# A change to a kernel

A Trainium2 kernel in raw Bass. Each change is traced through the code before it is run; then its result is given, and at the end why.

## The inputs

From the reference program:

~~~python
D_MODEL = 2048
BATCH = 1
SEQ = 256
DEPTH = 1
D_MIX = D_MODEL
D_POOL = D_MIX // 2
POOL_WINDOWS = (2, 4, 8, 16)
N_POOL_GROUPS = len(POOL_WINDOWS)
POOL_GROUP = D_POOL // N_POOL_GROUPS
D_ATTN = D_MIX - D_POOL
HEAD_DIM = 128
N_HEADS = D_ATTN // HEAD_DIM
IDX_HEADS = 16
IDX_DIM = 64
TOPK_MAX = 256
Q_BLOCK = 128
D_FF = 5632
CONV_WIDTH = 3
EPS = 1e-6
D_IN = D_POOL + 3 * D_ATTN + IDX_HEADS * IDX_DIM + IDX_DIM + IDX_HEADS
MOBA_HEADS = 8
MOBA_HEAD_DIM = 128
MOBA_WIDTH = MOBA_HEADS * MOBA_HEAD_DIM
MOBA_BLOCK = 256
MOBA_TOPK = 3
MOBA_Q_CHUNK = 64
PARTIAL_ROPE_DIM = MOBA_HEAD_DIM // 4
MLA_HEADS = 8
MLA_NOPE_DIM = 128
MLA_ROPE_DIM = 64
MLA_V_DIM = 128
MLA_Q_RANK = 512
MLA_KV_RANK = 256
MLA_WIDTH = MLA_HEADS * MLA_V_DIM
MLA_Q_BLOCK = 128
ROPE_THETA = 500000.0
D_FF_2 = -(-8 * D_MODEL // (3 * 256)) * 256
N_BRANCHES = 2
IN_SIZES = (MOBA_WIDTH, MOBA_WIDTH, MOBA_WIDTH, MLA_Q_RANK, MLA_KV_RANK, MLA_ROPE_DIM, N_BRANCHES * D_MODEL)
def setup_inputs(seed=0):
    out = dict(first_inputs(seed))
    for name, value in second_inputs(seed + 1).items():
        if name != "x":
            out[name + "_2"] = value
    return out
def setup_inputs(seed=0):
    import zlib
    import numpy as np
    out = dict(_drawn_inputs(seed))
    spreads = {}
    factors = {'pool_scale': 4.567,
     'q_norm_g': 8.0,
     'k_norm_g': 8.0,
     'ffn_norm_g': 3.956,
     'conv_b': 7.842,
     'attn_norm_2': 8.0,
     'q_norm_2': 8.0,
     'kv_norm_2': 8.0,
     'ffn_norm_2': 4.745,
     'final_norm_2': 2.813}
    for name, (base, spread) in spreads.items():
        noise = np.random.default_rng([zlib.crc32(name.encode()), seed]).standard_normal(out[name].shape)
        drawn = base * np.exp(spread * noise) if base else spread * noise
        out[name] = jnp.asarray(drawn.astype(out[name].dtype))
    for name, factor in factors.items():
        out[name] = (out[name] * factor).astype(out[name].dtype)
    return out
~~~

## The kernel

This version passes the check below. Parts that the changes do not touch are left out, as marked.

~~~python
import concourse.bass as bass
from concourse import mybir
from contextlib import ExitStack
import math
import numpy as np
F32 = mybir.dt.float32
F32R = mybir.dt.float32r
I32 = mybir.dt.int32
ALU = mybir.AluOpType
ACT = mybir.ActivationFunctionType
AX = mybir.AxisListType
P = 128
S = 256
NT = S // P
D = 2048
KT = D // P
CW = 512
KC = 2
RING = 4
LEAD = 3
DFF = 5632
FT = DFF // P
PAIRS = DFF // CW
HD = 128
NH = 8
TOPK = 64
IDX_HEADS, IDX_DIM = 16, 64
WINDOWS = (2, 4, 8, 16)
ROPE_A, ROPE_B = 32, 64
EPS = 1e-6
FMIN = -3.4028234663852886e38
ROPE_THETA = 500000.0
ROUND = 1.5 * 2.0 ** 23
TWO_PI = (6.28125, 1.93500518798828125e-3, 3.019915981956753e-07)
BIG = 3.3e38
KEYS = P + S
G_ATTN1, G_FFN1, G_ATTN2, G_FFN2, G_POOL, G_CQ, G_CKV, G_Q, G_K = 0, 16, 32, 48, 64, 72, 76, 78, 79
G_ROWS = 80
CONV_COL = G_ROWS
CT = 2 * DFF // P
def rel_unit(u):
    return (0, 8 * u, 8, P) if u < 2 else (1, 4 * (u - 2), 4, S)
def plan():
    groups, first, at = [], [], {}
    def group(*g):
        first.append(first[-1] + len(groups[-1][3]) if groups else 0)
        groups.append(g)
        return first[-1] + len(g[3])
    def put(n, *step):
        at.setdefault(n, []).append(step)
    whole = list(range(KT // KC))
# ... lines 52 to 69 left out
    def attend(a, which, pair):
        put(a, "scores", which, pair)
        put(a + 1, "mask", which)
        put(a + 2, "exp", which)
        put(a + 3, "norm", which)
        put(a + 4, "turn_p", which)
        put(a + 5, "copy_p", which)
        put(a + 6, "pv", which, pair)
        put(a + 7, "split_y", which, pair)
    def residual(n, g, b, gain):
        put(b, "res", g, n)
        put(b + 1, "square", g, n)
        if gain is not None:
# ... lines 83 to 95 stand in the diff
        for name, col in (("q1", 1024), ("k1", 2048), ("v1", 3072)):
            b = group("w_in", col + CW * half, CW, whole, "x")
            copy_out(b, "v" if name == "v1" else "stage", name, half)
            if name == "q1" and half == 0:
                for r in range(TOPK // 8):
# ... lines 101 to 107 stand in the diff
        put(b + 1, "pool_d", n, len(groups) - 1); put(b + 2, "copy_d", n)
        put(b + 3, "pool_y", n); put(b + 4, "split_pool", n)
    for n in range(4):
        b = group("w_out", CW * n, CW, [0, 1, 4, 5, 6, 7, 2, 3] if n == 0 else whole, "y")
        residual(n, len(groups) - 1, b, G_FFN1)
    up1 = b
# ... lines 114 to 119 stand in the diff
    b = group("w_in_2", 3072, 512, whole, "x")
    put(b, "evac", "stage", len(groups) - 1); put(b + 1, "lat_square", "cq", len(groups) - 1)
# ... lines 122 to 128 left out
    for name, col in (("qa", 0), ("ka", 1024), ("va", 2048)):
# ... lines 130 to 135 left out
    for name, col in (("qa", 0), ("ka", 1024), ("va", 2048)):
# ... lines 137 to 167 left out
        self.now, self.i, self.per = 0, None, 0
    def value(self, more=0):
# ... lines 170 to 175 left out
def two_layer_kernel(nc, a, out):
    groups, first, at, up1, up2, n_end = plan()
    G_UP1 = first.index(up1)
    G_UP2 = first.index(up2)
# ... lines 180 to 182 left out
    with ctx:
        def sb(name, shape, dt=F32, c=ctx):
            return c.enter_context(nc.sbuf_tensor(name, shape, dt))
        def sem(name):
            return ctx.enter_context(nc.semaphore(name))
        x = sb("x_res", [P, NT, D])
        xT_hi, xT_lo = sb("xT_hi", [P, KT, S], F32R), sb("xT_lo", [P, KT, S], F32R)
# ... lines 190 to 196 stand in the diff
        gqk = sb("gqk", [P, 1])
        cos, sin = sb("cos", [P, NT, 48]), sb("sin", [P, NT, 48])
        sumsq, meansq, rstd = sb("sumsq", [P, NT, 4]), sb("meansq", [P, NT]), sb("rstd", [P, NT])
        pos_i, pos_f = sb("pos_i", [P, NT], I32), sb("pos_f", [P, NT])
# ... lines 201 to 205 left out
        with ExitStack() as r:
            y_hi, y_lo = sb("y_hi", [P, KT, S], F32R, r), sb("y_lo", [P, KT, S], F32R, r)
            with ExitStack() as q:
# ... lines 209 to 212 left out
                pool_w = sb("pool_w", [P, 4, 2, S], F32, q)
                kiT = sb("kiT", [P, S], F32, q)
                kdup = sb("kdup", [P, NT, P], F32, q)
                widx = sb("widx", [P, NT, IDX_HEADS], F32, q)
# ... lines 217 to 241 left out
                rtmp = sb("rtmp", [P, 2, CW], F32, q)
# ... lines 243 to 261 stand in the diff
        heads_mean, heads_rstd, heads_scaled, roped = sem("heads_mean"), sem("heads_rstd"), sem("heads_scaled"), sem("roped")
        rel_full, rel_done, isc_added = sem("rel_full"), sem("rel_done"), sem("isc_added")
        scores_full, scores_masked, exp_done, p_ready = sem("scores_full"), sem("scores_masked"), sem("exp_done"), sem("p_ready")
        lat_squared, lat_mean, lat_rstd = sem("lat_squared"), sem("lat_mean"), sem("lat_rstd")
        gates_open, mixed, kr_zeroed = sem("gates_open"), sem("mixed"), sem("kr_zeroed")
# ... lines 267 to 272 stand in the diff
            if name == "w_uq_2":
# ... lines 274 to 279 left out
        def with_loop(eng, counts, body, per):
# ... lines 281 to 288 left out
            for k, c in counts.items():
                c.now, c.i, c.per = start[k] + per[k] * (PAIRS - 1), None, 0
# ... lines 291 to 298 stand in the diff
                slot = chunk.now % RING
                views = weight_view(name, col, width, c)
                for k, v in enumerate(views):
# ... lines 302 to 306 left out
                    sp.dma_start(d, v).then_inc(w_loaded[slot], 16)
# ... lines 308 to 313 left out
            while g < len(groups):
# ... lines 315 to 317 left out
                elif g == G_UP2:
                    with_loop(sp, {"chunk": chunk}, lambda j: pair(j, "w_gate_2", 0, "w_up_2", 0), {"chunk": 16})
                    g += 2 * PAIRS
# ... lines 321 to 353 stand in the diff
                ins.then_inc(pool_step, 1)
            def power(n):
# ... lines 356 to 370 stand in the diff
                pool.wait_ge(lat_mean, n_lat[0])
                pool.tensor_tensor(lrstd[:, k], lmean[:, k], minus_half[:, 0:NT], ALU.pow).then_inc(lat_rstd, 1)
            def on_rope(kind, g):
                pool.wait_ge(acc_taken[g % 2], 2 * (g // 2 + 1))
                pool.wait_ge(tables, 2)
                for t in range(NT):
                    st = stage[:, g % 2, t]
                    if kind == "a":
                        half, nh = ROPE_A // 2, 4
                        src = st.rearrange("p (h e) -> p h e", e=HD)[:, :, 0:ROPE_A]
                        f0 = 0
                    else:
                        half, nh = ROPE_B // 2, (1 if kind == "kr" else NH)
                        src = (st[:, 256:320] if kind == "kr" else st).rearrange("p (h e) -> p h e", e=ROPE_B)
# ... lines 385 to 403 left out
                    else:
                        step(pool.tensor_tensor(x1, tmp[0], tmp[1], ALU.subtract))
                        step(pool.tensor_tensor(x2, tmp[2], tmp[3], ALU.add))
# ... lines 407 to 413 stand in the diff
                        pool.wait_ge(rel_full, 6)
                        pool.dma_start(pool_w[:], a["pool_w"].rearrange("w (k p) d -> p w k d", p=P)).then_inc(pool_loaded, 16)
# ... lines 416 to 418 left out
        def _(pe):
            chunk, group, splits, copies = Count(), Count(), Count(), Count()
            rels, atts, convs, pvs, lats = Count(), Count(), Count(), [0], []
            roped_n, scaled_n = [0], [0]
            free = {}
            def wait_bank(*banks):
                for b in banks:
                    if b in free:
                        pe.wait_ge(*free[b])
            def turn(bank, pos, src, part=P):
                return pe.transpose(T[bank][:, pos:pos + part], src, ident[0:part, 0:part])
# ... lines 430 to 453 left out
            def stream(g, width, ks, kind, need=None, steps=None, table=True):
                if g is None or g >= 2:
                    pe.wait_ge(acc_taken[group.now % 2], 2 * group.turns(2))
                for c, kc in enumerate(ks):
                    if need and c in need:
                        pe.wait_ge(*need[c])
                    pe.wait_ge(w_split_lo, chunk.value(1))
# ... lines 461 to 465 left out
                    if table:
                        run(chunk.now - 1)
# ... lines 468 to 476 stand in the diff
                free[0] = (copy_done, copies.now)
            def four(bank, pick, done, n):
# ... lines 479 to 482 left out
            def turn_copy(name, g):
# ... lines 484 to 544 left out
            def on_pv(which, pair):
# ... lines 546 to 552 left out
                last.then_inc(split_full, 1)
# ... lines 554 to 559 stand in the diff
                    o, w = T[cc // 2][:, (cc % 2) * S:(cc % 2 + 1) * S], 2 * n + cc // 2
# ... lines 561 to 567 left out
            def on_pool_y(n):
                wait_bank(2, 3)
                pe.wait_ge(copy_done, copies.now)
                pe.wait_ge(pool_loaded, 16)
# ... lines 572 to 600 left out
            def on_turn_kr():
# ... lines 602 to 605 left out
                turn(0, P, krd[:, 1]).then_inc(copy_full, 1)
                copies.now += 1
                free[0] = (copy_done, copies.now)
            def on_turn_kn(k, g):
                wait_bank(0)
                pe.wait_ge(acc_taken[g % 2], 2 * (g // 2 + 1))
                four(0, lambda cc, t: stage[:, g % 2, t, 2 * cc * P:(2 * cc + 1) * P], copy_full, 1)
# ... lines 613 to 619 stand in the diff
            def run(n):
# ... lines 621 to 635 stand in the diff
                splits.now += 1
                free[b] = (split_lo, splits.now)
# ... lines 638 to 640 left out
            def taken_before(par):
                pe.wait_ge(acc_taken[par], 2 * group.turns(2, -1) + 2)
            def turn_conv(par, banks, first=False):
# ... lines 644 to 646 left out
                else:
                    pe.wait_ge(conv_done, convs.value())
# ... lines 649 to 704 left out
        def _(act):
# ... lines 706 to 708 left out
            def split(name, width):
                slot = chunk.now % RING
                loads[slot].now += 2 if name == "w_uq_2" else 1
                act.wait_ge(w_loaded[slot], loads[slot].sixteens())
                if chunk.per or chunk.now >= RING:
                    act.wait_ge(w_used, chunk.value(1 - RING))
                act.activation(w_hi[:, slot, :, 0:width], w_raw[:, slot, :, 0:width], ACT.Copy).then_inc(w_split_hi, 1)
                chunk.now += 1
# ... lines 717 to 720 left out
            def on_evac(kind, g, *dest):
# ... lines 722 to 726 left out
                for t in range(NT):
                    scale = rstd[:, t:t + 1]
                    if name in ("w_uq_2", "w_ukv_2"):
                        k = 0 if name == "w_uq_2" else 1
                        scale = lrstd[:, k, t:t + 1]
                    src = acc[g % 2][t][:, 0:width]
# ... lines 733 to 740 left out
                    if kind == "ukv":
# ... lines 742 to 744 left out
                        src = src.rearrange("p (h a e) -> p h a e", h=2, a=2)[:, :, 0]
                    act.activation(o, src, ACT.Copy, scale=scale).then_inc(acc_taken[g % 2], 1)
            def copied(out_, bank, width=CW, scale=1.0):
                copies.now += 1
                act.wait_ge(copy_full, copies.now)
                act.activation(out_, T[bank][:, 0:width], ACT.Copy, scale=scale).then_inc(copy_done, 1)
# ... lines 751 to 757 stand in the diff
                    scale = {"k1": gqk[:], "qa": HD ** -0.5, "qn": (HD + ROPE_B) ** -0.5, "qr": (HD + ROPE_B) ** -0.5}.get(name, 1.0)
                    o = dest[:, k * half + 2 * b:k * half + 2 * b + 2].rearrange("p a b -> p (a b)")
                    copied(o, b, CW, scale)
            def on_relu(u):
# ... lines 762 to 766 left out
                act.activation(rel[:, CW:2 * CW], T[3][:], ACT.Relu).then_inc(rel_done, 1)
# ... lines 768 to 790 left out
            def high(outs, bank, gain=None):
# ... lines 792 to 794 left out
                for k, o in enumerate(outs):
                    w = CW // n
                    scale = 1.0 if gain is None else cols[:, gain + k:gain + k + 1]
# ... lines 798 to 809 left out
            def on_split_lat(kind):
                o, gain = (cqT, G_CQ) if kind == "cq" else (ckvT, G_CKV)
                for b in range(2 if kind == "cq" else 1):
                    high([o[:, 0, 2 * b], o[:, 0, 2 * b + 1]], b, gain + 2 * b)
# ... lines 814 to 835 stand in the diff
                v = gate[:, n].rearrange("p a b c -> p (a b c)")
                act.activation(v, v, ACT.Sigmoid).then_inc(gates_open, 1)
            mine = {"evac": on_evac, "copy_ki": on_copy_ki, "copy2": on_copy2, "relu": on_relu, "exp": on_exp,
# ... lines 839 to 865 stand in the diff
                for t in range(NT):
# ... lines 867 to 872 stand in the diff
                    last = act.activation(dest[:, 2 * (bank % 2) + cc], T[bank][:, cc * S:(cc + 1) * S], ACT.Identity,
                                          scale=cols[:, bass.ds(j * 4 + (k + 2 * CT), 1)],
                                          bias=cols[:, bass.ds(j * 4 + (k + 3 * CT), 1)])
# ... lines 876 to 891 stand in the diff
                    splits.now += 1
                    act.wait_ge(split_full, splits.value())
                    act.activation(f_hi[:, bass.ds(j * 4 + 2 * b, 2)].rearrange("p a b -> p (a b)"), T[b][:], ACT.Copy).then_inc(split_hi, 1)
            def feed_forward(layer, g0):
                par = g0 % 2
# ... lines 897 to 924 left out
            while g < len(groups):
# ... lines 926 to 937 left out
                steps = {}
# ... lines 939 to 944 stand in the diff
            step_n, splits, convs, seeds, hiddens, silus = Count(), Count(), Count(), Count(), Count(), Count()
            takens = [Count(), Count()]
            n_rstd, n_squared, n_att, n_rel, n_lat, n_heads, n_scaled = [0], [0], [0], [0], [0], [0], [0]
            def link(ins):
                ins.then_inc(dve_step, 1)
                step_n.now += 1
            def linked():
                dve.wait_ge(dve_step, step_n.value())
            def split(width):
                slot = chunk.now % RING
                chunk.now += 1
                dve.wait_ge(w_split_hi, chunk.value())
                dve.tensor_tensor(w_lo[:, slot, :, 0:width], w_raw[:, slot, :, 0:width],
                                  w_hi[:, slot, :, 0:width].bitcast(F32), ALU.subtract).then_inc(w_split_lo, 1)
            def finished(g):
                dve.wait_ge(w_used, first[g] + len(groups[g][3]))
# ... lines 961 to 971 stand in the diff
                    st = stage[:, g % 2, t]
# ... lines 973 to 978 left out
                mul, add = (1.0, HD * EPS) if name == "q1" else (1.0 / HD, EPS)
                dve.tensor_scalar(hmean[:], hsum[:], mul, add, ALU.mult, ALU.add).then_inc(heads_mean, 1)
# ... lines 981 to 987 left out
            def on_isc(u):
# ... lines 989 to 992 left out
                for k in range(nh):
# ... lines 994 to 1000 left out
                    link(last)
                linked()
# ... lines 1003 to 1008 stand in the diff
                spans = ((0, P), (P, KEYS))
# ... lines 1010 to 1068 left out
            def on_split_lat(kind):
                o, gain = (cqT, G_CQ) if kind == "cq" else (ckvT, G_CKV)
# ... lines 1071 to 1076 left out
            def on_res(g, n):
                finished(g)
                for t in range(NT):
                    v = x[:, t, n * CW:(n + 1) * CW]
                    dve.tensor_tensor(v, acc[g % 2][t][:], v, ALU.add).then_inc(acc_taken[g % 2], 1)
            def mean(sums):
                dve.wait_ge(squared, sums)
# ... lines 1084 to 1089 stand in the diff
            def on_lat_rstd(kind):
                n_squared[0] += 2
                dve.wait_ge(squared, n_squared[0])
                k = ("cq", "ckv").index(kind)
                dve.tensor_scalar(lmean[:, k], lsum[:, k], 1.0 / (512, 256)[k], EPS, ALU.mult, ALU.add).then_inc(lat_mean, 1)
            def on_turn_kr():
                dve.memset(krT[:], 0.0).then_inc(kr_zeroed, 1)
            def on_mix_a(n, g):
                finished(g)
                dve.wait_ge(gates_open, n + 1)
                for t in range(NT):
                    v = gate[:, n, 0, t]
                    last = dve.tensor_tensor(v, acc[g % 2][t][:], v, ALU.mult)
                    last.then_inc(acc_taken[g % 2], 1)
            def on_mix_b(n, g):
                finished(g)
                for t in range(NT):
                    v = gate[:, n, 1, t]
                    dve.tensor_tensor(v, acc[g % 2][t][:], v, ALU.mult).then_inc(acc_taken[g % 2], 1)
                dve.wait_ge(acc_taken[g % 2], 2 * (g // 2 + 1))
                for t in range(NT):
                    last = dve.tensor_tensor(stage[:, 0, t], gate[:, n, 0, t], gate[:, n, 1, t], ALU.add)
                last.then_inc(mixed, 1)
# ... lines 1113 to 1119 stand in the diff
                        mine[step_](*args)
            dve.memset(minus_half[:], -0.5).then_inc(consts_set, 1)
# ... lines 1122 to 1149 stand in the diff
                for tap, back in ((1, 1), (0, 2)):
# ... lines 1151 to 1161 left out
            def multiply():
# ... lines 1163 to 1178 stand in the diff
                last.then_inc(acc_taken[par], 1)
                takens[par].now += 2
            def product_low(j):
                for b in range(2):
                    splits.now += 1
                    dve.wait_ge(split_hi, splits.value())
                    v = bass.ds(j * 4 + 2 * b, 2)
                    dve.tensor_tensor(f_lo[:, v].rearrange("p a b -> p (a b)"), T[b][:],
                                      f_hi[:, v].rearrange("p a b -> p (a b)").bitcast(F32), ALU.subtract).then_inc(split_lo, 1)
            def feed_forward(layer, g0):
                par = g0 % 2
# ... lines 1190 to 1227 left out
                g += 1
# ... lines 1229 to 1244 stand in the diff
    pool = np.zeros((P, 4, KEYS), np.float32)
    for w, window in enumerate(WINDOWS):
        inside = (t[:, None] <= t[None, :]) & (t[:, None] > t[None, :] - window)
        m = inside / np.minimum(t + 1, window)[None, :] - np.eye(S)
        pool[:, w, 0:S], pool[:, w, S:] = m[0:P], m[P:, P:]
    freq = np.concatenate([ROPE_THETA ** (-np.arange(0, d, 2) / d) for d in (ROPE_A, ROPE_B)])
    return {"c_ident": np.eye(P, dtype=np.float32),
            "c_causal": np.ascontiguousarray(np.concatenate([causal[0:P, 0:P], causal[P:, :]], axis=1)),
            "c_pool": pool, "c_freq": np.ascontiguousarray(np.broadcast_to(freq.astype(np.float32), (P, 48)))}
def kernel(**inputs):
    import concourse.bacc as bacc
# ... lines 1256 to 1262 stand in the diff
        views[name] = view[0] if name in _LAYER else view
# ... lines 1264 to 1267 left out
~~~

## The check

Each version is built for the chip and then run in the instruction-level simulator with its race detector on. The run must end, and the outputs must be finite and agree with the reference within bounds. A version can fail by a data race, a semaphore race, a deadlock, NaN or inf, wrong values, a read of memory that it has not written, or a refusal by the build. The simulator fills memory that was never written with NaN and refuses most reads of bytes that still belong to an earlier tile.

## Change 1, to the kernel above

~~~diff
--- before.py
+++ after.py
@@ -83,13 +83,20 @@
             put(b + 1, "turn_x", n, g)
             put(b + 2, "split_x", n, gain, 0)
             put(b + 3, "split_x", n, gain, 1)
+        else:
+            put(b + 2 if n == 3 else b + 3, "times_gain", n)
         if n == 3:
-            put(b + 3, "rstd")
-    b = group("w_in", 5120, 80, whole, "x")
-    put(b, "evac_kw", 0); put(b + 1, "turn_ki"); put(b + 2, "copy_ki")
+            put(b + (3 if gain is not None else 1), "rstd")
+    for n in range(4):
+        put(n, "square0", n)
+    put(4, "rstd0")
+    put(5, "turn_taps"); put(6, "copy_taps")
     for n in range(2):
         b = group("w_in", 4096 + CW * n, CW, whole, "x")
         copy_out(b, "stage", "qi", n)
+        if n == 0:
+            b = group("w_in", 5120, 80, whole, "x")
+            put(b, "evac_kw", len(groups) - 1); put(b + 1, "turn_ki", len(groups) - 1); put(b + 2, "copy_ki")
     for u in range(6):
         put(27 + 2 * u, "rel", u); put(28 + 2 * u, "relu", u); put(28 + 2 * u, "isc", u)
     for half in range(2):
@@ -101,7 +108,7 @@
                     put(b + 8 + r, "topk", r)
                 put(b + 16, "select")
     attend(50, "one", 0); attend(58, "one", 1)
-    attend(73, "one", 2); attend(81, "one", 3)
+    attend(70, "one", 2); attend(78, "one", 3)
     for n in range(2):
         b = group("w_in", CW * n, CW, whole, "x")
         put(b, "evac", "stage", len(groups) - 1)
@@ -114,6 +121,7 @@
     for j in range(PAIRS):
         group("w_up", CW * j, CW, whole, "x")
         b = group("w_up", DFF + CW * j, CW, whole, "x")
+    put(b + 30, "angles")
     for n in range(4):
         b = group("w_down", CW * n, CW, list(range(FT // KC)), "f")
         residual(n, len(groups) - 1, b, G_ATTN2)
@@ -190,7 +198,8 @@
         w_raw = sb("w_raw", [P, RING, KC, CW])
         w_hi, w_lo = sb("w_hi", [P, RING, KC, CW], F32R), sb("w_lo", [P, RING, KC, CW], F32R)
         stage = sb("stage", [P, 2, NT, CW])
-        half_a, half_b = sb("half_a", [P, 4, S]), sb("half_b", [P, 4, S])
+        halves = sb("halves", [P, 2, 4, S])
+        half_a, half_b = halves[:, 0], halves[:, 1]
         ident = sb("ident", [P, P])
         causal = sb("causal", [P, KEYS])
         cols = sb("cols", [P, G_ROWS + 4 * CT])
@@ -243,19 +252,22 @@
         with ExitStack() as r:
             f_hi, f_lo = sb("f_hi", [P, FT, S], F32R, r), sb("f_lo", [P, FT, S], F32R, r)
         rows = stage[:, 0].rearrange("p a b -> p (a b)")
-        junk = half_b[:].rearrange("p a b -> p (a b)")
-        pbuf = half_a[:].rearrange("p a b -> p (a b)")[:, 0:2 * KEYS]
-        pT = half_b[:].rearrange("p a b -> p (a b)")[:, 0:2 * KEYS]
-        rel = half_a[:].rearrange("p a b -> p (a b)")
-        fgain = w_raw[:].rearrange("p a b c -> p (a b c)")[:, 0:D]
+        junk = half_b.rearrange("p a b -> p (a b)")
+        pbuf = half_a.rearrange("p a b -> p (a b)")[:, 0:2 * KEYS]
+        pT = half_b.rearrange("p a b -> p (a b)")[:, 0:2 * KEYS]
+        rel = half_a.rearrange("p a b -> p (a b)")
+        fgain = halves[:].rearrange("p s a b -> p (s a b)")
         acc = [[ctx.enter_context(nc.psum_tensor(f"acc{g}{t}", [P, CW], F32)) for t in range(NT)] for g in range(2)]
         T = [ctx.enter_context(nc.psum_tensor(f"bank{b}", [P, CW], F32)) for b in range(4)]
         w_loaded = [sem(f"w_loaded{i}") for i in range(RING)]
         w_split_hi, w_split_lo, w_used = sem("w_split_hi"), sem("w_split_lo"), sem("w_used")
         acc_taken = [sem("acc_taken0"), sem("acc_taken1")]
-        x_loaded, const_loaded, rows_loaded, pool_loaded = sem("x_loaded"), sem("const_loaded"), sem("rows_loaded"), sem("pool_loaded")
+        x_loaded = [sem(f"x_loaded{n}") for n in range(4)]
+        const_loaded, ident_loaded, rows_loaded, taps_loaded, pool_loaded = (sem(n) for n in (
+            "const_loaded", "ident_loaded", "rows_loaded", "taps_loaded", "pool_loaded"))
         fgain_loaded, stored = sem("fgain_loaded"), sem("stored")
-        cols_turned, cols_ready, angles, tables = sem("cols_turned"), sem("cols_ready"), sem("angles"), sem("tables")
+        cols_turned, cols_ready, taps_turned, taps_ready = (sem(n) for n in ("cols_turned", "cols_ready", "taps_turned", "taps_ready"))
+        gqk_ready, premultiplied, angles, tables = sem("gqk_ready"), sem("premultiplied"), sem("angles"), sem("tables")
         consts_set, squared, mean_ready, rstd_ready = sem("consts_set"), sem("squared"), sem("mean_ready"), sem("rstd_ready")
         split_full, split_hi, split_lo = sem("split_full"), sem("split_hi"), sem("split_lo")
         copy_full, copy_done = sem("copy_full"), sem("copy_done")
@@ -267,6 +279,7 @@
         conv_full, conv_seeded, conv_done, silu_done = sem("conv_full"), sem("conv_seeded"), sem("conv_done"), sem("silu_done")
         hidden, hidden_hi, f_ready = sem("hidden"), sem("hidden_hi"), sem("f_ready")
         dve_step, pool_step, normalised = sem("dve_step"), sem("pool_step"), sem("normalised")
+        normalised_act = sem("normalised_act")
         block = ctx.enter_context(nc.Block())
         def weight_view(name, col, width, c):
             w = a[name]
@@ -291,8 +304,9 @@
         @block.sync
         def _(sp):
             chunk, loads = Count(), [Count() for _ in range(RING)]
-            sp.dma_start(x[:, 0], a["x"][0, 0:P, :]).then_inc(x_loaded, 16)
-            sp.dma_start(x[:, 1], a["x"][0, P:S, :]).then_inc(x_loaded, 16)
+            def load_x(n):
+                sp.dma_start(x[:, :, n * CW:(n + 1) * CW],
+                             a["x"][0].rearrange("(t p) d -> p t d", p=P)[:, :, n * CW:(n + 1) * CW]).then_inc(x_loaded[n], 16)
             def load(name, col, width, c):
                 if chunk.now >= RING:
                     sp.wait_ge(w_split_lo, chunk.value(1 - RING))
@@ -321,33 +335,29 @@
                 else:
                     name, col, width, ks, _ = groups[g]
                     for c in ks:
+                        if chunk.now < 4:
+                            load_x(chunk.now)
                         load(name, col, width, c)
+                        if name == "w_down_2" and col == 0 and c == 16:
+                            sp.dma_start(fgain, a["final_norm_2"].rearrange("(a n) -> a n", a=1).to_broadcast([P, D]))\
+                              .then_inc(fgain_loaded, 16)
                     g += 1
-            sp.wait_ge(w_split_lo, chunk.now)
-            sp.dma_start(fgain, a["final_norm_2"].rearrange("(a n) -> a n", a=1).to_broadcast([P, D])).then_inc(fgain_loaded, 16)
             for t in range(NT):
                 for h in range(2):
-                    sp.wait_ge(normalised, 2 * t + h + 1)
+                    if t == 1 and h == 1:
+                        sp.wait_ge(normalised_act, 1)
+                    else:
+                        sp.wait_ge(normalised, 2 * t + h + 1)
                     sp.dma_start(out[0, t * P:(t + 1) * P, h * 1024:(h + 1) * 1024],
                                  x[:, t, h * 1024:(h + 1) * 1024]).then_inc(stored, 16)
             sp.wait_ge(stored, 16 * 2 * NT)
         @block.gpsimd
         def _(pool):
-            def rows_of(v, n):
-                return v.rearrange("(r p) -> r p", p=P)
-            for name, r, n in (("attn_norm_g", G_ATTN1, 16), ("ffn_norm_g", G_FFN1, 16),
-                               ("attn_norm_2", G_ATTN2, 16), ("ffn_norm_2", G_FFN2, 16),
-                               ("pool_scale", G_POOL, 8), ("q_norm_2", G_CQ, 4), ("kv_norm_2", G_CKV, 2),
-                               ("q_norm_g", G_Q, 1), ("k_norm_g", G_K, 1)):
-                pool.dma_start(rows[r:r + n, 0:P], rows_of(a[name], n)).then_inc(rows_loaded, 16)
-            for k in range(3):
-                pool.dma_start(rows[0:CT, (k + 1) * P:(k + 2) * P], rows_of(a["conv_w"][k, :], CT)).then_inc(rows_loaded, 16)
-            pool.dma_start(rows[0:CT, 4 * P:5 * P], rows_of(a["conv_b"], CT)).then_inc(rows_loaded, 16)
-            pool.dma_start(ident[:], a["c_ident"]).then_inc(const_loaded, 16)
             pool.dma_start(causal[:], a["c_causal"]).then_inc(const_loaded, 16)
             pool.dma_start(pool_m[:], a["c_pool"]).then_inc(const_loaded, 16)
             pool.dma_start(cos[:, 0, :], a["c_freq"]).then_inc(const_loaded, 16)
-            pool.dma_start(pos_i[:], a["positions_2"][0, :].rearrange("(t p) -> p t", p=P), allow_slow_non_contiguous=True).then_inc(const_loaded, 16)
+            pool.dma_start(pos_i[:], a["positions_2"][0, :].rearrange("(t p) -> p t", p=P),
+                           allow_slow_non_contiguous=True).then_inc(const_loaded, 16)
             n_rstd, n_heads, n_roped, n_lat, steps = [0], [0], [0], [0], [0]
             def step(ins):
                 steps[0] += 1
@@ -356,15 +366,14 @@
                 pool.wait_ge(mean_ready, n + 1)
                 pool.tensor_tensor(rstd[:], meansq[:], minus_half[:, 0:NT], ALU.pow).then_inc(rstd_ready, 1)
             pool.wait_ge(consts_set, 1)
-            power(0)
             def on_heads(kind, g):
                 n_heads[0] += 1
                 pool.wait_ge(heads_mean, n_heads[0])
                 pool.tensor_tensor(hrstd[:].rearrange("p a b -> p (a b)"), hmean[:].rearrange("p a b -> p (a b)"),
                                    minus_half[:], ALU.pow).then_inc(heads_rstd, 1)
             def on_rstd():
+                power(n_rstd[0])
                 n_rstd[0] += 1
-                power(n_rstd[0])
             def on_lat(kind):
                 k = ("cq", "ckv").index(kind)
                 n_lat[0] += 1
@@ -407,7 +416,7 @@
                 n_roped[0] += 1
                 pool.wait_ge(pool_step, steps[0])
                 pool.sem_inc(roped, 1)
-            mine = {"headsq": on_heads, "rstd": on_rstd, "lat_rstd": on_lat, "rope": on_rope}
+            mine = {"headsq": on_heads, "rstd": on_rstd, "rstd0": on_rstd, "lat_rstd": on_lat, "rope": on_rope}
             for n in range(n_end + 8):
                 for step_, *args in at.get(n, []):
                     if step_ == "isc" and args[0] == 5:
@@ -468,9 +477,16 @@
                     if steps and c in steps:
                         steps[c]()
                 group.now += 1
-            def turn_ki():
+            def on_turn_taps():
                 wait_bank(0)
-                pe.wait_ge(acc_taken[0], 2)
+                pe.wait_ge(taps_loaded, 16)
+                for k in range(4):
+                    last = turn(0, k * CT, rows[0:CT, (k + 1) * P:(k + 2) * P], CT)
+                last.then_inc(taps_turned, 1)
+                free[0] = (taps_ready, 1)
+            def turn_ki(g):
+                wait_bank(0)
+                pe.wait_ge(acc_taken[g % 2], 2 * (g // 2 + 1))
                 turn(0, 0, kdup[:, 0])
                 turn(0, P, kdup[:, 1]).then_inc(copy_full, 1)
                 copies.now += 1
@@ -554,6 +570,7 @@
                 splits.now += 1
                 free[2] = (split_lo, splits.now)
             def on_pool_d(n, g):
+                pe.wait_ge(const_loaded, 16 * 4)
                 wait_bank(0, 1)
                 pe.wait_ge(acc_taken[g % 2], 2 * (g // 2 + 1))
                 for cc in range(4):
@@ -613,7 +630,7 @@
                 copies.now += 1
                 free[0] = (copy_done, copies.now)
             mix_n = [0]
-            mine = {"turn_ki": turn_ki, "turn_copy": turn_copy, "rel": on_rel, "scores": on_scores,
+            mine = {"turn_taps": on_turn_taps, "turn_ki": turn_ki, "turn_copy": turn_copy, "rel": on_rel, "scores": on_scores,
                     "turn_p": on_turn_p, "pv": on_pv, "pool_d": on_pool_d, "pool_y": on_pool_y,
                     "turn_x": on_turn_x, "turn_lat": on_turn_lat, "turn_mix": on_turn_mix,
                     "turn_kr": on_turn_kr, "turn_kn": on_turn_kn}
@@ -621,15 +638,12 @@
                 for step_, *args in at.get(n, []):
                     if step_ in mine:
                         mine[step_](*args)
-            pe.wait_ge(rows_loaded, 16 * 13)
-            pe.wait_ge(const_loaded, 16 * 5)
-            turn(0, 0, rows[0:G_ROWS, 0:P], G_ROWS)
-            for k in range(4):
-                last = turn(0, G_ROWS + k * CT, rows[0:CT, (k + 1) * P:(k + 2) * P], CT)
-            last.then_inc(cols_turned, 1)
+            pe.wait_ge(rows_loaded, 16)
+            pe.wait_ge(ident_loaded, 16)
+            turn(0, 0, rows[0:G_ROWS, 0:P], G_ROWS).then_inc(cols_turned, 1)
             free[0] = (cols_ready, 1)
-            pe.wait_ge(x_loaded, 32)
             for m in range(KT // 2):
+                pe.wait_ge(x_loaded[m // 2], 16)
                 b = (m + 1) % 4
                 wait_bank(b)
                 four(b, lambda cc, t: x[:, t, (2 * m + cc) * P:(2 * m + cc + 1) * P], split_full, 1)
@@ -751,7 +765,7 @@
             def on_copy_ki():
                 copied(kiT[:], 0, S)
             def on_copy2(name, half):
-                act.wait_ge(cols_ready, 2)
+                act.wait_ge(gqk_ready, 1)
                 for b in range(2):
                     dest, k = {"qi": (qiT, 4), "q1": (q1T, 4), "k1": (k1T, 4), "qa": (qaT, 0), "ka": (kaT, 0),
                                "qn": (qnT, 4), "qr": (qrT, 0)}[name]
@@ -814,22 +828,33 @@
             def on_split_mix(n):
                 for b in range(2):
                     high([m_hl[:, n, 0, 2 * b:2 * b + 2].rearrange("p a b -> p (a b)")], b)
-            def square(src, k, dest):
+            def square(src, k, dest, last_layer=False):
                 if n_squared[0]:
                     act.wait_ge(squared, n_squared[0])
-                act.activation(junk[:, k * CW:(k + 1) * CW][:, 0:src.shape[1]], src, ACT.Square, accum_out=dest).then_inc(squared, 1)
+                bin_ = T[2 + k][:] if last_layer else junk[:, k * CW:(k + 1) * CW]
+                act.activation(bin_[:, 0:src.shape[1]], src, ACT.Square, accum_out=dest).then_inc(squared, 1)
                 n_squared[0] += 1
             def on_square(g, n):
                 act.wait_ge(*taken(g))
                 for t in range(NT):
-                    square(x[:, t, n * CW:(n + 1) * CW], t, sumsq[:, t, n:n + 1])
+                    square(x[:, t, n * CW:(n + 1) * CW], t, sumsq[:, t, n:n + 1], g > G_UP2)
             def on_lat_square(kind, g):
                 act.wait_ge(*taken(g))
                 k, w = (0, 512) if kind == "cq" else (1, 256)
                 for t in range(NT):
                     square(stage[:, g % 2, t, 0:w], t, lsum[:, k, t:t + 1])
+            def on_square0(n):
+                for t in range(NT):
+                    square(x[:, t, n * CW:(n + 1) * CW], t, sumsq[:, t, n:n + 1])
             def on_rstd():
                 n_rstd[0] += 1
+            def on_copy_taps():
+                act.wait_ge(taps_turned, 1)
+                act.activation(cols[:, CONV_COL:CONV_COL + 4 * CT], T[0][:, 0:4 * CT], ACT.Copy).then_inc(taps_ready, 1)
+            def on_angles():
+                act.wait_ge(angles, 1)
+                act.activation(sin[:], sin[:], ACT.Sin).then_inc(tables, 1)
+                act.activation(cos[:], cos[:], ACT.Sin).then_inc(tables, 1)
             def on_sigmoid(n):
                 for k in range(2):
                     act.wait_ge(acc_taken[k], last_gate[k])
@@ -839,27 +864,23 @@
                     "copy_p": on_copy_p, "copy_d": on_copy_d, "copy_kr": on_copy_kr, "copy_kn": on_copy_kn,
                     "split_y": on_split_y, "split_x": on_split_x, "split_pool": on_split_pool,
                     "split_lat": on_split_lat, "split_mix": on_split_mix, "square": on_square,
-                    "lat_square": on_lat_square, "rstd": on_rstd, "sigmoid": on_sigmoid}
+                    "lat_square": on_lat_square, "rstd": on_rstd, "sigmoid": on_sigmoid,
+                    "square0": on_square0, "rstd0": on_rstd, "copy_taps": on_copy_taps, "angles": on_angles}
             def run(n):
                 for step_, *args in at.get(n, []):
                     if step_ in mine:
                         mine[step_](*args)
+            act.dma_start(ident[:], a["c_ident"]).then_inc(ident_loaded, 16)
+            act.dma_start(rows[0:G_ROWS, 0:P], a["gains"]).then_inc(rows_loaded, 16)
+            act.dma_start(rows[0:CT, P:5 * P].rearrange("p (k c) -> p k c", c=P),
+                          a["taps"].rearrange("k (r c) -> r k c", c=P)).then_inc(taps_loaded, 16)
             act.wait_ge(cols_turned, 1)
-            act.activation(cols[:], T[0][:, 0:G_ROWS + 4 * CT], ACT.Copy).then_inc(cols_ready, 1)
+            act.activation(cols[:, 0:G_ROWS], T[0][:, 0:G_ROWS], ACT.Copy).then_inc(cols_ready, 1)
             act.wait_ge(cols_ready, 1)
-            act.wait_ge(x_loaded, 32)
             for m in range(KT // 2):
                 high([xT_hi[:, 2 * m], xT_hi[:, 2 * m + 1]], (m + 1) % 4, G_ATTN1 + 2 * m)
-                if m == 3:
-                    for c in range(2):
-                        split("w_in", groups[0][2])
-            for n in range(4):
-                for t in range(NT):
-                    square(x[:, t, n * CW:(n + 1) * CW], t, sumsq[:, t, n:n + 1])
-            n_rstd[0] = 1
-            act.wait_ge(angles, 1)
-            act.activation(sin[:], sin[:], ACT.Sin).then_inc(tables, 1)
-            act.activation(cos[:], cos[:], ACT.Sin).then_inc(tables, 1)
+                if m < RING:
+                    split("w_in", groups[0][2])
             def evac_hidden(par):
                 act.wait_ge(w_used, chunk.value(-LEAD - 1))
                 act.wait_ge(rstd_ready, n_rstd[0])
@@ -867,6 +888,7 @@
                     act.activation(stage[:, par, t], acc[par][t][:], ACT.Copy, scale=rstd[:, t:t + 1]).then_inc(acc_taken[par], 1)
             def seed(bank, dest, j, base):
                 convs.now += 1
+                act.wait_ge(taps_ready, 1)
                 act.wait_ge(conv_full, convs.value())
                 for cc in range(2):
                     k = CONV_COL + base + 2 * (bank % 2) + cc
@@ -876,16 +898,16 @@
                 last.then_inc(conv_seeded, 1)
             def silu():
                 act.wait_ge(conv_done, convs.value())
-                act.activation(half_a[:], half_a[:], ACT.Silu).then_inc(silu_done, 1)
+                act.activation(half_a, half_a, ACT.Silu).then_inc(silu_done, 1)
             def hidden_high(j):
                 hiddens.now += 1
                 act.wait_ge(hidden, hiddens.value())
-                act.activation(f_hi[:, bass.ds(j * 4, 4)], half_b[:], ACT.Copy).then_inc(hidden_hi, 1)
+                act.activation(f_hi[:, bass.ds(j * 4, 4)], half_b, ACT.Copy).then_inc(hidden_hi, 1)
             def gate_silu(par):
                 act.wait_ge(w_used, chunk.value(-LEAD - 1))
                 act.wait_ge(rstd_ready, n_rstd[0])
                 for t in range(NT):
-                    act.activation(half_a[:].rearrange("p (t a) b -> p t (a b)", t=NT)[:, t], acc[par][t][:], ACT.Silu,
+                    act.activation(half_a.rearrange("p (t a) b -> p t (a b)", t=NT)[:, t], acc[par][t][:], ACT.Silu,
                                    scale=rstd[:, t:t + 1]).then_inc(acc_taken[par], 1)
             def product_high(j):
                 for b in range(2):
@@ -939,6 +961,10 @@
                 g += 1
             for n in range(n_end - LEAD, n_end + 8):
                 run(n)
+            act.wait_ge(rstd_ready, 5)
+            act.wait_ge(premultiplied, 8)
+            v = x[:, 1, D // 2:D]
+            act.activation(v, v, ACT.Copy, scale=rstd[:, 1:2]).then_inc(normalised_act, 1)
         @block.vector
         def _(dve):
             chunk = Count()
@@ -961,11 +987,12 @@
             def on_evac_kw(g):
                 finished(g)
                 dve.wait_ge(rstd_ready, 1)
+                bank = acc[g % 2]
                 for t in range(NT):
                     r = rstd[:, t:t + 1]
-                    dve.tensor_scalar(widx[:, t], acc[0][t][:, 64:80], r, 2.0 ** -5, ALU.mult, ALU.mult)
-                    dve.tensor_scalar(kdup[:, t, 0:64], acc[0][t][:, 0:64], r, None, ALU.mult)
-                    dve.tensor_scalar(kdup[:, t, 64:128], acc[0][t][:, 0:64], r, None, ALU.mult).then_inc(acc_taken[0], 1)
+                    dve.tensor_scalar(widx[:, t], bank[t][:, 64:80], r, 2.0 ** -5, ALU.mult, ALU.mult)
+                    dve.tensor_scalar(kdup[:, t, 0:64], bank[t][:, 0:64], r, None, ALU.mult)
+                    dve.tensor_scalar(kdup[:, t, 64:128], bank[t][:, 0:64], r, None, ALU.mult).then_inc(acc_taken[g % 2], 1)
             def on_headsq(name, g):
                 dve.wait_ge(acc_taken[g % 2], 2 * (g // 2 + 1))
                 for t in range(NT):
@@ -1003,6 +1030,7 @@
                 dve.sem_inc(isc_added, 1)
             def on_topk(r):
                 if r == 0:
+                    dve.wait_ge(const_loaded, 16 * 4)
                     link(dve.tensor_tensor(isc[:], isc[:], causal[:], ALU.min))
                 linked()
                 src = isc[:] if r == 0 else picked[:, (r - 1) % 2]
@@ -1084,6 +1112,29 @@
                 link(dve.tensor_reduce(meansq[:], sumsq[:], AX.X, ALU.add))
                 linked()
                 dve.tensor_scalar(meansq[:], meansq[:], 1.0 / D, EPS, ALU.mult, ALU.add).then_inc(mean_ready, 1)
+            def on_angles():
+                ang, turns_, r_ = (rel[:, k * 128:k * 128 + 96].rearrange("p (t f) -> p t f", t=NT) for k in range(3))
+                dve.wait_ge(const_loaded, 16 * 4)
+                link(dve.tensor_copy(pos_f[:], pos_i[:])); linked()
+                for t in range(NT):
+                    link(dve.tensor_scalar(ang[:, t], cos[:, 0], pos_f[:, t:t + 1], None, ALU.mult))
+                linked()
+                link(dve.tensor_scalar(turns_, ang, 1.0 / (2 * math.pi), ROUND, ALU.mult, ALU.add)); linked()
+                link(dve.tensor_scalar(turns_, turns_, ROUND, None, ALU.subtract)); linked()
+                src = ang
+                for c in TWO_PI:
+                    link(dve.scalar_tensor_tensor(r_, turns_, -c, src, ALU.mult, ALU.add)); linked()
+                    src = r_
+                link(dve.tensor_scalar(sin[:], r_, -math.pi + 1e-6, math.pi - 1e-6, ALU.max, ALU.min)); linked()
+                link(dve.tensor_scalar(cos[:], sin[:], -1.0, None, ALU.mult)); linked()
+                link(dve.tensor_tensor(cos[:], cos[:], sin[:], ALU.min)); linked()
+                dve.tensor_scalar(cos[:], cos[:], math.pi / 2, None, ALU.add).then_inc(angles, 1)
+            def on_times_gain(n):
+                dve.wait_ge(squared, n_squared[0] + (2 * (n + 1) if n < 3 else 0))
+                dve.wait_ge(fgain_loaded, 16)
+                for t in range(NT):
+                    v = x[:, t, n * CW:(n + 1) * CW]
+                    dve.tensor_tensor(v, v, fgain[:, n * CW:(n + 1) * CW], ALU.mult).then_inc(premultiplied, 1)
             def on_rstd():
                 n_squared[0] += 8
                 mean(n_squared[0])
@@ -1113,7 +1164,8 @@
             mine = {"evac_kw": on_evac_kw, "headsq": on_headsq, "headscale": on_headscale, "isc": on_isc, "topk": on_topk,
                     "select": on_select, "mask": on_mask, "norm": on_norm, "split_y": on_split_y, "split_x": on_split_x,
                     "split_pool": on_split_pool, "split_lat": on_split_lat, "split_mix": on_split_mix, "res": on_res,
-                    "rstd": on_rstd, "lat_rstd": on_lat_rstd, "mix_a": on_mix_a, "turn_kr": on_turn_kr, "mix_b": on_mix_b}
+                    "rstd": on_rstd, "lat_rstd": on_lat_rstd, "mix_a": on_mix_a, "turn_kr": on_turn_kr, "mix_b": on_mix_b,
+                    "rstd0": on_rstd, "angles": on_angles, "times_gain": on_times_gain}
             def run(n):
                 for step_, *args in at.get(n, []):
                     if step_ in mine:
@@ -1122,28 +1174,9 @@
             dve.wait_ge(cols_ready, 1)
             for m in range(KT // 2):
                 low([xT_lo[:, 2 * m], xT_lo[:, 2 * m + 1]], [xT_hi[:, 2 * m], xT_hi[:, 2 * m + 1]], (m + 1) % 4, G_ATTN1 + 2 * m)
-                if m == 3:
-                    for c in range(2):
-                        split(groups[0][2])
-            dve.tensor_tensor(gqk[:], cols[:, G_Q:G_Q + 1], cols[:, G_K:G_K + 1], ALU.mult).then_inc(cols_ready, 1)
-            n_squared[0] = 8
-            mean(8)
-            ang, turns_, r_ = (rel[:, k * 128:k * 128 + 96].rearrange("p (t f) -> p t f", t=NT) for k in range(3))
-            dve.wait_ge(const_loaded, 16 * 5)
-            link(dve.tensor_copy(pos_f[:], pos_i[:])); linked()
-            for t in range(NT):
-                link(dve.tensor_scalar(ang[:, t], cos[:, 0], pos_f[:, t:t + 1], None, ALU.mult))
-            linked()
-            link(dve.tensor_scalar(turns_, ang, 1.0 / (2 * math.pi), ROUND, ALU.mult, ALU.add)); linked()
-            link(dve.tensor_scalar(turns_, turns_, ROUND, None, ALU.subtract)); linked()
-            src = ang
-            for c in TWO_PI:
-                link(dve.scalar_tensor_tensor(r_, turns_, -c, src, ALU.mult, ALU.add)); linked()
-                src = r_
-            link(dve.tensor_scalar(sin[:], r_, -math.pi + 1e-6, math.pi - 1e-6, ALU.max, ALU.min)); linked()
-            link(dve.tensor_scalar(cos[:], sin[:], -1.0, None, ALU.mult)); linked()
-            link(dve.tensor_tensor(cos[:], cos[:], sin[:], ALU.min)); linked()
-            dve.tensor_scalar(cos[:], cos[:], math.pi / 2, None, ALU.add).then_inc(angles, 1)
+                if m < RING:
+                    split(groups[0][2])
+            dve.tensor_tensor(gqk[:], cols[:, G_Q:G_Q + 1], cols[:, G_K:G_K + 1], ALU.mult).then_inc(gqk_ready, 1)
             def convolve(bank, dest, j, base):
                 seeds.now += 1
                 dve.wait_ge(conv_seeded, seeds.value())
@@ -1163,16 +1196,16 @@
                 silus.now += 1
                 dve.wait_ge(silu_done, silus.value())
                 dve.wait_ge(conv_done, convs.value())
-                dve.tensor_tensor(half_b[:], half_a[:], half_b[:], ALU.mult).then_inc(hidden, 1)
+                dve.tensor_tensor(half_b, half_a, half_b, ALU.mult).then_inc(hidden, 1)
             def hidden_low(j):
                 hiddens.now += 1
                 dve.wait_ge(hidden_hi, hiddens.value())
                 v = bass.ds(j * 4, 4)
-                dve.tensor_tensor(f_lo[:, v], half_b[:], f_hi[:, v].bitcast(F32), ALU.subtract).then_inc(f_ready, 1)
+                dve.tensor_tensor(f_lo[:, v], half_b, f_hi[:, v].bitcast(F32), ALU.subtract).then_inc(f_ready, 1)
             def product(par):
                 dve.wait_ge(w_used, chunk.value(-LEAD - 1))
                 for t in range(NT):
-                    sg = half_a[:].rearrange("p (t a) b -> p t (a b)", t=NT)[:, t]
+                    sg = half_a.rearrange("p (t a) b -> p t (a b)", t=NT)[:, t]
                     last = dve.scalar_tensor_tensor(stage[:, 0, t], acc[par][t][:], rstd[:, t:t + 1], sg, ALU.mult, ALU.mult)
                     if t == 0:
                         last.then_inc(acc_taken[par], 1)
@@ -1229,16 +1262,13 @@
             for n in range(n_end - LEAD, n_end + 8):
                 run(n)
             dve.wait_ge(rstd_ready, 5)
-            dve.wait_ge(fgain_loaded, 16)
-            for t in range(NT):
-                for h in range(2):
-                    v = x[:, t, h * 1024:(h + 1) * 1024]
-                    dve.scalar_tensor_tensor(v, v, rstd[:, t:t + 1], fgain[:, h * 1024:(h + 1) * 1024],
-                                             ALU.mult, ALU.mult).then_inc(normalised, 1)
-_FIRST = ["x", "attn_norm_g", "w_in", "pool_w", "pool_scale", "q_norm_g", "k_norm_g", "w_out", "ffn_norm_g", "w_up",
-          "conv_w", "conv_b", "w_down", "positions_2", "final_norm_2"]
-_LAYER = ["attn_norm_2", "w_in_2", "q_norm_2", "w_uq_2", "kv_norm_2", "w_ukv_2", "w_branch_a_2", "w_branch_b_2",
-          "w_out_2", "ffn_norm_2", "w_gate_2", "w_up_2", "w_down_2"]
+            dve.wait_ge(premultiplied, 8)
+            for t, h in ((0, 0), (0, 1), (1, 0)):
+                v = x[:, t, h * 1024:(h + 1) * 1024]
+                dve.tensor_scalar(v, v, rstd[:, t:t + 1], None, ALU.mult).then_inc(normalised, 1)
+_WHOLE = ["x", "w_in", "pool_w", "w_out", "w_up", "w_down", "positions_2", "final_norm_2"]
+_LAYER = ["w_in_2", "w_uq_2", "w_ukv_2", "w_branch_a_2", "w_branch_b_2", "w_out_2", "w_gate_2", "w_up_2", "w_down_2"]
+_GAINS = ["attn_norm_g", "ffn_norm_g", "attn_norm_2", "ffn_norm_2", "pool_scale", "q_norm_2", "kv_norm_2", "q_norm_g", "k_norm_g"]
 def shape_constants():
     t = np.arange(S)
     causal = np.where(t[None, :] <= t[:, None], np.float32(BIG), np.float32(FMIN)).astype(np.float32)
@@ -1256,7 +1286,10 @@
     from concourse.bass_utils import run_bass_kernel_spmd
     nc = bacc.Bacc("TRN2", target_bir_lowering=False, num_devices=1)
     arrays, views = {}, {}
-    for name, value in [(n, inputs[n]) for n in _FIRST + _LAYER] + list(shape_constants().items()):
+    laid_out = {n: inputs[n] for n in _WHOLE + _LAYER}
+    laid_out["gains"] = np.concatenate([np.reshape(inputs[n], (-1, P)) for n in _GAINS])
+    laid_out["taps"] = np.concatenate([inputs["conv_w"], np.reshape(inputs["conv_b"], (1, -1))])
+    for name, value in (laid_out | shape_constants()).items():
         value = np.ascontiguousarray(value)
         arrays[f"in_{name}"] = value
         view = nc.dram_tensor(f"in_{name}", value.shape, mybir.dt.from_np(value.dtype), kind="ExternalInput").ap()
~~~

### Trace

1. The hunks, in order.
 - Plan: `times_gain`, final `rstd` at b+1, `square0`, `rstd0` and `turn_taps` as steps, kw moved to g=1, attends at 70/78, `angles` at b+30.
 - SBUF: `halves` replaces `half_a`/`half_b`; `fgain` moves from `w_raw` to `halves`.
 - Semaphores: `x_loaded[4]`, `ident_loaded`, `taps_*`, `gqk_ready`, `premultiplied`, `normalised_act`.
 - SP: x in four column loads, `fgain` at c==16 of `w_down_2`, a new store wait.
 - Pool: row loads removed, `power` renumbered.
 - PE: taps turned in bank 0 at step 5, `turn_ki(g)`, per-column x waits.
 - ACT: three DMAs, squares into T[2]/T[3], four early splits, last quarter scaled.
 - DVE: `evac_kw` by parity, angles moved, gain multiplied early, four early splits.
 - Host: `gains` and `taps` arrays.

2. Host layout. `_GAINS` gives 16+16+16+16+8+4+2+1+1 = 80 rows, in the order of G_ATTN1=0 … G_Q=78, G_K=79. `taps` is three rows of `conv_w` and one of `conv_b`; the "k (r c) -> r k c" view gives [88,4,128], matching `rows[0:CT, P:5*P]`, 512 of 1024 columns. The transposes land at k*88 in T[0], 352 of 512 columns, and cols 80..431 receive them. Tap and gain positions agree.

3. Is `rows` (stage slot 0) overwritten before the taps are turned? The first group is now qi0, g=0, eight chunks, b=8; its evacuation writes `stage[:, 0]`. ACT runs `copy_taps` at step 6, with `act.wait_ge(taps_turned, 1)`, ahead of step 8. PE increments it on the last transpose, after `taps_loaded`. The overwrite is ordered. The next PE use of T[0] takes `free[0] = (taps_ready, 1)`. ACT's `seed` waits `taps_ready`, and DVE's convolve follows `conv_seeded`.

4. x loads. `load_x(chunk.now)` runs for chunks 0..3, before any ring wait, so all four are issued. PE waits `x_loaded[m // 2]`: m=0,1 read columns 0..511, m=6,7 read 1536..2047. Does ACT's `square0`, with no x wait, read early? All eight `high` calls precede it and wait on PE transposes that followed those loads; every column is covered.

5. Early splits. ACT and DVE now split chunks 0..3, alternating with m. Chunk 3 is slot 3, so `chunk.now >= RING` is false; loads need only `w_loaded`. PE m=4 waits bank 1 through `split_lo`, which DVE raises at m=0 before its own split. No cycle in the prologue. The main loops (lines 897 to 937 and 1190 to 1227), which must step over four chunks where two were presplit, are left out. If they name the number two, the counts go wrong; nothing printed shows that.

6. First rstd. Eight squares at steps 0..3 raise `squared` to 8. DVE at step 4 adds 8 and waits 8. Pool `power(0)` waits `mean_ready` 1, later `power(4)` waits 5: rstd0, FFN1, ATTN2, FFN2, final, five in all. ACT's n_rstd becomes 1 at step 4, before the evacuation at 8.

7. kw at g=1: chunks 8..15, b=16. `evac_kw` reads acc[1] and raises `acc_taken[1]` twice; `turn_ki` waits 2*(1//2+1) = 2. qi1 is g=2, b=24. Copies keep one order on PE and ACT: qi0, ki, qi1. `rel` begins at 27. The second evacuation into stage slot 0 at 24 follows ACT's `copied` for qi0, which waited for the PE read.

8. Constants. Pool now raises `const_loaded` four times: causal, pool_m, cos, pos_i. `topk` r=0, `pool_d` and `on_angles` each wait 64. `select` and `mask` follow `topk` on DVE. `ident` has its own wait before the first transpose. `gqk` has one producer, waited in `on_copy2`.

9. q1/k1 half 1 end at b=56 and 64, so k1 is copied at 69; v1 half 1 is evacuated at 72 and pv comes at 76. Pair 2 splits at 77, pool 0 at 84, pair 3 at 85, pool 1 at 92. The former order was 80, 84, 88, 92 for the same sequence, so counted `split_lo` waits keep their meaning. Pool 0 now meets pair 3 closely: PE does `pool_d` 81, `turn_p` 82, `pool_y` 83, `pv` 84; ACT does `copy_d` 82, `copy_p` 83, `split_pool` 84, `split_y` 85. `pool_y` waits on copies whose ACT side needs only PE step 82, so there is no cycle.

10. Angles at b+30 fall in the second `w_down` group. `rel` is half_a; its last reader is DVE's own hidden multiply, after ACT's `silu_done`. Squares there use half_b. `cos[:, 0]` is consumed before `cos` is rewritten, with `linked()` between. ACT waits `angles`, pool rope waits `tables` 2.

11. Does the `fgain` DMA overwrite halves still in use? It is issued after `load` for chunk 16 of the group, which waited for the split of chunk 13. Last half_b use is the FFN2 squares on ACT and half_a is last read by DVE's `product`. DVE raises `w_split_lo` in order, and the Trainium skill's VectorE and queue statements make its queue strict FIFO; the count chains through `w_split_hi` from ACT. The last product belongs to the pair loop or its first trailing steps, well ahead of chunk 13. The exact trailing step is in left-out lines. Last-layer squares no longer write half_b: `g > G_UP2` sends them to T[2]/T[3].

12. Are T[2] and T[3] free then? ScalarE may write 4-byte PSUM data, as the PSUM page of the Trainium skill allows. The printed FFN2 split code uses banks 0 and 1; earlier bank-2/3 readers on DVE precede `on_res`, whose `acc_taken` ACT waits. PE does not refill them.

13. Final scaling. For n<3, `times_gain` waits n_squared + 2(n+1), so 2, 4, 6 squares beyond the base. For n=3, `rstd` at b+1 has added 8, and step b+2 waits the full value. Squares therefore read x before the gain. `premultiplied` reaches 8; DVE scales (0,0),(0,1),(1,0), raising `normalised` to 3, and ACT scales (1,1). SP waits 1, 2, 3 and `normalised_act` 1. Each region has one writer.

14. Weighing. Every printed count closes. The riskiest new access is the `fgain` DMA into `halves`, closed by `sp.wait_ge(w_split_lo, chunk.value(1 - RING))`. The four early splits against an unprinted loop are the remaining doubt, which would show as a hang. The forecast is a pass.

Verdict before the run: it passes the check (chance of passing: 72 in 100).

### Result

The version passed the check.

## Why change 1 passed

A near version deadlocked:

~~~text
DeadlockException: Deadlock detected!
simulate(): machine quiescent with 6 timeline(s) still parked — deadlock:
  The program has branches, so an instruction said to be still to come may never run.
  Core 0: DVE is stuck at I-14661 (EventSemaphore, just before kernel.py:1137): squared (Sem129) is 44 and must be >= 52. Everything found on this core that adds to it has run; ACT I-12578 (Activation, kernel.py:835) is the last in program order.
[cut]
~~~

From that version to this one:

~~~diff
--- before.py
+++ after.py
@@ -1131,5 +1131,5 @@
                 dve.tensor_scalar(cos[:], cos[:], math.pi / 2, None, ALU.add).then_inc(angles, 1)
             def on_times_gain(n):
-                dve.wait_ge(squared, n_squared[0] + 2 * (n + 1))
+                dve.wait_ge(squared, n_squared[0] + (2 * (n + 1) if n < 3 else 0))
                 dve.wait_ge(fgain_loaded, 16)
                 for t in range(NT):
~~~

The fragile place is the counted wait in `on_times_gain`, which multiplies `x` in place by the gain and so must follow the ACT squares that read the same columns. For n = 0, 1, 2 the step comes before the last `rstd`, so DVE's `n_squared[0]` still excludes the final eight squares and `2 * (n + 1)` is added. For n = 3 the plan puts `rstd` at `b + 1` and `times_gain` at `b + 2`. `on_rstd` has then already run `n_squared[0] += 8`.

The totals are five `rstd` passes of 8 and two latent passes of 2, which is 44. Before the last pass the base is 36, so the first three waits are 38, 40 and 42. The passing line adds 0 for n = 3 and waits for 44, which `mean` has already met.

The near version added 8 again and waited for 52. Its message says `squared` "is 44 and must be >= 52" and that everything which adds to it has run. The pair is named by the message, and the one differing line is `dve.wait_ge(squared, ...)`. The deciding rule comes from the code: a wait may not ask for more increments than the program makes.

On a chip. No chip run of this version is shown, and a pass in the simulator leaves that open.

The trace in hindsight. The forecast was right. Step 13 decided it: with n = 3, "`rstd` at b+1 has added 8, and step b+2 waits the full value", which is 44.

Step 11 is false in "which waited for the split of chunk 13": at c = 16 `chunk.value(1 - RING)` asks for 13 splits of that group, so the last one is chunk 12, the former holder of the slot.

Steps 5 and 11 rested on left-out lines: the main loops after four early splits, and the trailing step of the last `product`. The passing run settles both for the simulator. Step 14 named the `fgain` DMA as the riskiest access, while the near version shows the `squared` count was the place that broke.

To carry over. When a consumer's step is placed after the step that advances its own expected count, recompute the wait for each trip, the last one above all, and compare it with the total increments the program makes.
